# A change to a kernel

A Trainium2 kernel in raw Bass. Each change is traced through the code before it is run; then its result is given, and at the end why.

## The inputs

From the reference program:

~~~python
D_MODEL = 1024
BATCH = 1
SEQ = 256
DEPTH = 1
A_HEADS = 8
A_HEAD_DIM = 64
A_WIDTH = A_HEADS * A_HEAD_DIM
DILATED_PATTERNS = ((128, 1), (512, 4), (2048, 16))
BAND_BLOCK = 128
B_HEADS = 4
QK_NOPE_DIM = 128
QK_ROPE_DIM = 64
QK_HEAD_DIM = QK_NOPE_DIM + QK_ROPE_DIM
V_HEAD_DIM = 128
Q_LORA_RANK = 256
KV_LORA_RANK = 256
B_WIDTH = B_HEADS * V_HEAD_DIM
ROPE_THETA = 10000.0
Q_BLOCK = 128
MIX_WIDTH = A_WIDTH + B_WIDTH
IN_PROJ_WIDTH = 3 * A_WIDTH + Q_LORA_RANK + KV_LORA_RANK + QK_ROPE_DIM
NUM_BUCKETS = 32
MAX_DISTANCE = 2048
N_EXPERTS = 32
TOP_K = 4
D_FF = D_MODEL
SWIGLU_LIMIT = 7.0
SWIGLU_ALPHA = 1.702
EXPERT_BLOCK = 256
RMS_EPS = 1e-6
kernel_name = 'hybrid_dilated_mla_moe_block'
_drawn_inputs = setup_inputs
def setup_inputs(seed: int = 0) -> dict:
    key = jax.random.key(seed)
    ks = jax.random.split(key, 20)
    f32 = jnp.float32
    def nrm(k, shape, scale):
        return jax.random.normal(k, shape, f32) * scale
    def gain(k, shape):
        return 1.0 + 0.02 * jax.random.normal(k, shape, f32)
    L = DEPTH
    return {
        'x': nrm(ks[0], (BATCH, SEQ, D_MODEL), 1.0),
        'attn_norm_g': gain(ks[1], (L, D_MODEL)),
        'w_in': nrm(ks[2], (L, D_MODEL, IN_PROJ_WIDTH), D_MODEL ** -0.5),
        'a_q_norm_g': gain(ks[3], (L, A_HEAD_DIM)),
        'a_k_norm_g': gain(ks[4], (L, A_HEAD_DIM)),
        'rel_bias': nrm(ks[5], (NUM_BUCKETS, A_HEADS), 0.5),
        'q_a_norm_g': gain(ks[6], (L, Q_LORA_RANK)),
        'w_q_b': nrm(ks[7], (L, Q_LORA_RANK, B_HEADS * QK_HEAD_DIM), Q_LORA_RANK ** -0.5),
        'kv_a_norm_g': gain(ks[8], (L, KV_LORA_RANK)),
        'w_kv_b': nrm(ks[9], (L, KV_LORA_RANK, B_HEADS * (QK_NOPE_DIM + V_HEAD_DIM)), KV_LORA_RANK ** -0.5),
        'b_q_norm_g': gain(ks[10], (L, QK_HEAD_DIM)),
        'b_k_norm_g': gain(ks[11], (L, QK_HEAD_DIM)),
        'w_out': nrm(ks[12], (L, MIX_WIDTH, D_MODEL), MIX_WIDTH ** -0.5),
        'ffn_norm_g': gain(ks[13], (L, D_MODEL)),
        'router_w': nrm(ks[14], (L, D_MODEL, N_EXPERTS), D_MODEL ** -0.5),
        'router_b': nrm(ks[15], (L, N_EXPERTS), 0.01),
        'w_gate_up': nrm(ks[16], (L, N_EXPERTS, D_MODEL, 2 * D_FF), D_MODEL ** -0.5),
        'b_gate_up': nrm(ks[17], (L, N_EXPERTS, 2 * D_FF), 0.02),
        'w_down': nrm(ks[18], (L, N_EXPERTS, D_FF, D_MODEL), D_FF ** -0.5),
        'b_down': nrm(ks[19], (L, N_EXPERTS, D_MODEL), 0.02),
    }
def setup_inputs(seed=0):
    import zlib
    import numpy as np
    out = dict(_drawn_inputs(seed))
    spreads = {}
    factors = {'attn_norm_g': 3.108,
     'a_q_norm_g': 2.935,
     'a_k_norm_g': 6.662,
     'q_a_norm_g': 4.427,
     'b_q_norm_g': 3.984,
     'b_k_norm_g': 4.424,
     'b_gate_up': 5.194,
     'b_down': 21.341,
     'kv_a_norm_g': 3.209,
     'ffn_norm_g': 2.863,
     'router_b': 10.185}
    for name, (base, spread) in spreads.items():
        noise = np.random.default_rng([zlib.crc32(name.encode()), seed]).standard_normal(out[name].shape)
        drawn = base * np.exp(spread * noise) if base else spread * noise
        out[name] = jnp.asarray(drawn.astype(out[name].dtype))
    for name, factor in factors.items():
        out[name] = (out[name] * factor).astype(out[name].dtype)
    return out
~~~

## The kernel

This version passes the check below. Parts that the changes do not touch are left out, as marked.

~~~python
from contextlib import ExitStack
import numpy as np
import concourse.bass as bass
from concourse import mybir
F32 = mybir.dt.float32
BF16 = mybir.dt.bfloat16
I32 = mybir.dt.int32
ALU = mybir.AluOpType
ACT = mybir.ActivationFunctionType
AX = mybir.AxisListType.X
P = 128
SEQ, D = 256, 1024
TT = SEQ // P
KD = D // P
# ... lines 15 to 22 left out
EXPERTS, TOP_K, FF = 32, 4, 1024
# ... lines 24 to 33 left out
NCHUNK, DCHUNK = 4, 2
def constants():
    eye = np.eye(P, dtype=np.float32)
    iota = np.tile(np.arange(1, 65, dtype=np.float32), (P, 1))
    before = np.triu(np.ones((P, P), np.float32), 1)
# ... lines 39 to 55 left out
    count = sum(((d >= 0) & (d <= w) & (d % r == 0)).astype(np.float32) for w, r in ((128, 1), (512, 4), (2048, 16)))
    onehot = (bucket[None, :] == np.arange(BUCKETS)[:, None]).astype(np.float32)
    lnc = np.where(count > 0, np.log(np.maximum(count, 1)), NEG).astype(np.float32)
# ... lines 59 to 62 left out
class Steps:
    def __init__(self, sem, names):
        self.sem, self.names, self.next = sem, list(names), 0
# ... lines 66 to 68 left out
    def done(self, name, instruction):
        assert self.names[self.next] == name, (self.names[self.next], name)
        self.next += 1
        instruction.then_inc(self.sem, 1)
def layer_kernel(nc, x, attn_norm_g, w_in, a_q_norm_g, a_k_norm_g, rel_bias, q_a_norm_g, w_q_b, kv_a_norm_g,
                 w_kv_b, b_q_norm_g, b_k_norm_g, w_out, ffn_norm_g, router_w, router_b, w_gate_up, b_gate_up,
                 w_down, b_down, c_all, c_rel, out):
    with ExitStack() as ctx:
        def sb(name, shape, dt=F32):
            return ctx.enter_context(nc.sbuf_tensor(name, shape, dt))
        def sem(name):
            return ctx.enter_context(nc.semaphore(name))
        ring = sb("ring", [P, 2 * KD * 2 * FF])
        dring = sb("dring", [P, 2 * KD * D])
        GU = [ring[:, b * KD * 2 * FF:(b + 1) * KD * 2 * FF].rearrange("p (k n) -> p k n", k=KD) for b in range(2)]
# ... lines 84 to 127 left out
        before, ones = gu_flat[:, 640:768], gu_flat[:, 768:896]
# ... lines 129 to 131 left out
        def chunks_of(g, chunks=NCHUNK, groups=GROUPS):
# ... lines 133 to 210 left out
        table_in = R[0:EXPERTS, 320:320 + 3 * MORE]
        tdist = R[0:EXPERTS, 400:400 + MORE]
        tlow = R[0:EXPERTS, 440:440 + MORE]
        table = R[:, 480:480 + 3 * MORE]
        pairs = R[:, 560:561]
        PAIR = 2 * SLOT
        y_out = ring[:, 0:2 * D].rearrange("p (t n) -> p t n", t=TT)
        bank = [ctx.enter_context(nc.psum_tensor(f"bank{i}", [P, HALF], F32)) for i in range(8)]
        jobs = [("gA", "dve", "gA")]
        jobs += [(f"xT0{g}", "dve", f"xT0{g}") for g in range(2)] + [(n, "act", n) for n in ("pC0", "pE0", "pK0")]
        jobs += [("rel", "dve", "rel")]
        jobs += [(f"xT1{g}", "dve", f"xT1{g}") for g in range(2)] + [(n, "act", n) for n in ("pC1", "pE1", "pK1")]
        jobs += [("gB", "dve", "gB"), ("cT0", "dve", "cT0")]
        first_done = ("gA", "xT00", "xT01", "rel", "pC0", "pE0", "pK0", "xT10", "xT11", "gB", "cT0", "pC1", "pE1", "pK1")
        jobs += [(f"{n}0", "act", f"{n}0") for n in ("qba", "qbb", "kva", "kvb")]
        jobs += [("cT1", "dve", "cT1"), ("pQ0", "act", "pQ0")]
        jobs += [(f"{n}1", "act", f"{n}1") for n in ("qba", "qbb", "kva", "kvb", "pQ")]
        jobs += [("pV0", "act", "pV0")]
        for t in range(2):
            jobs += [(f"tnq{t}", "dve", f"tnq{t}"), (f"tnk{t}", "act", f"tnk{t}"),
                     (f"trq{t}", "act", f"trq{t}"), (f"trk{t}", "act", f"trk{t}"),
                     (f"taq{t}", "dve", f"taq{t}"), (f"tak{t}", "act", f"tak{t}")]
        heads_of = {"s0e": (0, [0, 2, 4, 6]), "s0o": (0, [1, 3, 5, 7]), "s0x": (0, [8, 10]), "s0y": (0, [9, 11]),
                    "s1a": (1, [0, 2]), "s1b": (1, [1, 3]), "s1c": (1, [4, 6]), "s1d": (1, [5, 7]),
                    "s1e": (1, [8, 10]), "s1f": (1, [9, 11])}
        place_of = {(t, h): (n, j) for n, (t, hs) in heads_of.items() for j, h in enumerate(hs)}
        jobs += [(n, "dve", f"s{t}h{hs[-1]}") for n, (t, hs) in heads_of.items()]
        jobs += [("pV1", "act", "pV1")]
        jobs += [(f"P0{g}", "act", f"P0{g}") for g in range(3)]
        jobs += [("vA0", "act", "vA0"), ("vB0", "dve", "vB0")]
        jobs += [(f"P1{g}", "dve" if g % 2 else "act", f"P1{g}") for g in range(6)]
        jobs += [("vA1", "act", "vA1"), ("vB1", "dve", "vB1")]
        tail = {"oP00": 0, "oP01": 1, "hT00": 4, "oP10": 2, "hT01": 5, "oP11": 3, "lg0": 4, "hT10": 5, "rank0": 4, "lg1": 5, "hT11": 4, "rank1": 5}
        bank_at = [n % 8 for n in range(len(jobs))] + [(len(jobs) + n) % 8 for n in tail.values()]
        ps_gate, ps_up, ps_a, ps_b = (bank[(len(jobs) + n) % 8] for n in range(4, 8))
        jobs += [(n, "dve", n if n[:4] != "rank" else f"posr{n[4]}") for n in tail]
        tail_done = ("oP00", "oP01", "hT00", "oP10", "hT01", "oP11a", "lg0", "hT10", "rank0", "oP11", "hT11", "lg1", "rank1")
        job_at = {n: i for i, (n, _, _) in enumerate(jobs)}
        def bank_of(name):
            return bank[bank_at[job_at[name]]]
        y_acc = [[bank_of(f"oP{t}{h}") for h in range(2)] for t in range(TT)]
        pe_steps, dve_steps, act_steps, pool_steps = sem("pe_steps"), sem("dve_steps"), sem("act_steps"), sem("pool_steps")
        PE = Steps(pe_steps, list(first_done) + [n for n, _, _ in jobs[:-len(tail)] if n not in first_done] + list(tail_done) + ["cnt", "cum", "gateT", "table"])
        ACTS = Steps(act_steps,
                     ["sqx0", "sqx1"]
                     + [f"{n}{t}" for t in range(2) for n in ("pC", "pE", "pK", "sqc", "sqc_b", "sqe")]
                     + [f"{n}0" for n in ("qba", "qbb", "kva", "kvb", "sqq", "sqk", "pQ", "sqa")]
                     + [f"{n}1" for n in ("qba", "qbb", "kva", "kvb", "sqq", "sqk", "pQ", "sqa")]
                     + ["pV0"]
                     + [f"{n}{t}" for t in range(2) for n in ("tnk", "trq", "trk", "tak")]
                     + [f"e0{h}" for h in range(12)] + [f"e1{h}" for h in range(8)] + ["P00", "P01", "P02"]
                     + [f"e1{h}" for h in range(8, 12)] + ["pV1", "vA0", "P10", "P12", "P14", "vA1"]
                     + ["sq2_00", "sq2_01", "hn0", "sq2_10", "exp0", "sq2_11", "hn1", "exp1"])
        DVE = Steps(dve_steps,
                    ["gA", "xT00", "xT01", "rx0", "rel", "xT10", "xT11", "rx1", "rc0", "gB", "ga", "gb", "cT0", "rc1", "cT1"]
                    + [f"{n}{t}" for t in range(2) for n in ("sumq", "rq", "sumk", "addk", "rk", "sumA", "rAq", "rAk", "nscale", "kpe", "kscale")]
                    + [f"{n}{t}" for t in range(2) for n in ("tnq", "taq")]
                    + [f"s0h{h}" for h in range(0, 4)] + ["max00"] + [f"s0h{h}" for h in range(4, 8)] + ["max01"]
                    + [f"s0h{h}" for h in range(8, 12)] + ["max02"]
                    + [f"s1h{h}" for h in range(0, 4)] + ["max10", "rden0"] + [f"s1h{h}" for h in range(4, 8)] + ["max11", "rden10"]
                    + [f"s1h{h}" for h in range(8, 12)] + ["max12", "rden11", "n12", "n13", "vB0", "rden12", "n14", "n15"]
                    + ["P11", "P13", "P15", "vB1"]
                    + ["low", "low4", "first0"]
                    + ["oP00", "y_seed00", "oP01", "hT00", "r20", "y_seed01", "oP10", "hT01", "y_seed10", "x_zero0", "x_zero1", "lg0"]
                    + [f"{n}0" for n in ("max8_", "top", "nm1_", "rep", "mask")]
                    + ["hT10", "posr0", "sel00", "oP11", "hT11", "r21", "lg1"]
                    + [f"{n}1" for n in ("max8_", "top", "nm1_", "rep", "mask")]
                    + ["posr1", "sel01", "y_seed11", "cnt", "x1", "x2", "x3"]
                    + [f"{n}{t}" for t in range(2) for n in ("gm", "gden", "grd", "gate")]
                    + ["cum", "td", "tge", "tlt", "tA", "tR", "tE"]
                    + ["table", "pairsum", "turns_fetch", "turns_less",
                       "slots_e", "main_e", "first_m", "first"])
        POOL = Steps(pool_steps,
                     ["half", "px0", "px1"]
                     + [f"{n}{t}" for t in range(2) for n in ("pc", "gk", "kc", "ks1", "ks2", "kadd")]
                     + [f"{n}{t}" for t in range(2) for n in ("gq", "qc", "qs1", "qs2", "qadd", "pq", "pk", "pa")]
                     + ["n00", "n01", "n02", "n10", "n11", "zero_y", "zero_G", "p20", "p21"])
        ld = {n: sem("ld_" + n) for n in ("x0", "x1", "g_attn", "gains", "ident", "const", "wCK0", "wCK1", "wCK2", "wCK4", "wCK6", "wQ", "wV", "lora", "rel", "small", "wout0", "wout1",
                                          "bias_a", "b_gu", "b_dn", "gain_pk")}
        st_rev, st_bias = sem("st_rev"), sem("st_bias")
# ... lines 291 to 297 stand in the diff
        gate_ready, up_ready, upgate_ready = sem("gate_ready"), sem("up_ready"), sem("upgate_ready")
        sig_ready, h_ready = sem("sig_ready"), sem("h_ready")
        t_done, hT_ready = sem("t_done"), sem("hT_ready")
        y_ready, y_final, out_ready = sem("y_ready"), sem("y_final"), sem("out_ready")
        dn_last, y_last0, y_last1, out_dve = sem("dn_last"), sem("y_last0"), sem("y_last1"), sem("out_dve")
        dn_early = [sem(f"dn_early{n}") for n in range(3)]
        dn_end = [sem(f"dn_end{q}") for q in range(2)]
        SEL_OPS = 4
        def fill(t, c, n=1):
            return t[:, c * (KD // NCHUNK):(c + n) * (KD // NCHUNK), :]
        def gu_dram(e, c, n=1):
            w = w_gate_up[e] if isinstance(e, int) else w_gate_up[bass.ds(e, 1)].rearrange("a d f -> (a d) f")
            return w.rearrange("(p k) f -> p k f", k=KD)[:, c * (KD // NCHUNK):(c + n) * (KD // NCHUNK), :]
        def dn_dram(e, c):
            rows = FF // DCHUNK
            w = w_down[e] if isinstance(e, int) else w_down[bass.ds(e, 1)].rearrange("a d f -> (a d) f")
            return w[c * rows:(c + 1) * rows, :].rearrange("(p k) f -> p k f", p=P)
        def dn_whole(e):
            w = w_down[e] if isinstance(e, int) else w_down[bass.ds(e, 1)].rearrange("a d f -> (a d) f")
            return w.rearrange("(c p k) f -> p c k f", c=DCHUNK, p=P)
        def dn_fill(b, c):
            return DN[b][:, c * (KD // DCHUNK):(c + 1) * (KD // DCHUNK), :]
        SLABS = ((0, 1), (1, 1), (2, 2), (4, 2), (6, 2))
        block = ctx.enter_context(nc.Block())
        @block.sync
        def _(sp):
            w_rows = w_in[0].rearrange("(k p) n -> p k n", p=P)
            w_out_rows = w_out[0].rearrange("(k p) n -> p k n", p=P)
            sp.dma_start(xs[:, 0, :], x[0, 0:P, :]).then_inc(ld["x0"], 16)
            for k, n in SLABS:
                sp.dma_start(w_ce[:, k:k + n], w_rows[:, k:k + n, C_COL:IN_W]).then_inc(ld[f"wCK{k}"], 16)
                if k:
                    sp.dma_start(w_k[:, k:k + n], w_rows[:, k:k + n, 512:1024]).then_inc(ld[f"wCK{k}"], 16)
            sp.dma_start(xs[:, 1, :], x[0, P:SEQ, :]).then_inc(ld["x1"], 16)
            sp.dma_start(iota, c_all[:, P:P + 64]).then_inc(ld["const"], 16)
            sp.dma_start(eye3, c_all[:, P + 64:C_SMALL]).then_inc(ld["const"], 16)
            sp.dma_start(gu_flat[:, 0:C_ALL_W - C_SMALL], c_all[:, C_SMALL:]).then_inc(ld["const"], 16)
            sp.dma_start(wqb, w_q_b[0].rearrange("(k p) n -> p k n", p=P)).then_inc(ld["lora"], 16)
            sp.dma_start(wkvb, w_kv_b[0].rearrange("(k p) n -> p k n", p=P)).then_inc(ld["lora"], 16)
            sp.dma_start(w_q, w_rows[:, :, 0:512]).then_inc(ld["wQ"], 16)
            sp.dma_start(w_v, w_rows[:, :, 1024:1536]).then_inc(ld["wV"], 16)
            for j in range(4):
                sp.dma_start(b_gu[j * EXPERTS:(j + 1) * EXPERTS, :], b_gate_up[0][:, j * HALF:(j + 1) * HALF]).then_inc(ld["b_gu"], 16)
            sp.dma_start(w_out_sb[0], w_out_rows[:, :, 0:HALF]).then_inc(ld["wout0"], 16)
            sp.dma_start(w_out_sb[1], w_out_rows[:, :, HALF:D]).then_inc(ld["wout1"], 16)
            for g, done in ((3, "pE1"), (0, "pK1"), (1, "pQ1")):
                sp.wait_ge(pe_steps, PE.at(done))
                for c in chunks_of(g):
                    sp.dma_start(fill(GU[0], c), gu_dram(0, c)).then_inc(gu_loaded[0][c], 16)
            for g in range(GROUPS):
                if g == 0:
                    sp.wait_ge(dve_steps, DVE.at("max12"))
                if g == 2:
                    sp.wait_ge(pe_steps, PE.at("pV1"))
                    for c in chunks_of(2):
                        sp.dma_start(fill(GU[0], c), gu_dram(0, c)).then_inc(gu_loaded[0][c], 16)
                    sp.wait_ge(pe_steps, PE.at("vB1"))
                for c in chunks_of(g):
                    sp.dma_start(fill(GU[1], c), gu_dram(1, c)).then_inc(gu_loaded[1][c], 16)
            def first_down(b, c, q):
                k = slice(2 * q, 2 * q + 2)
                sp.dma_start(dn_fill(b, c)[:, k, :], dn_dram(b, c)[:, k, :]).then_inc(dn_loaded[b], 16)
            first_down(1, 0, 1)
            sp.wait_ge(pe_steps, PE.at("oP10"))
            first_down(0, 0, 0)
            first_down(0, 0, 1)
            sp.wait_ge(pe_steps, PE.at("oP11a"))
            first_down(0, 1, 0)
            sp.wait_ge(pe_steps, PE.at("oP11"))
            first_down(0, 1, 1)
            first_down(1, 1, 1)
            sp.wait_ge(pe_steps, PE.at("lg1"))
            first_down(1, 0, 0)
            sp.wait_ge(dve_steps, DVE.at("y_seed11"))
            first_down(1, 1, 0)
            def expert(slot):
                if isinstance(slot, int):
                    return slot
# ... lines 376 to 390 stand in the diff
                    else:
# ... lines 392 to 398 stand in the diff
                sp.wait_ge(dn_used, i * (2 * DCHUNK) + 2 * DCHUNK)
                for q in range(2):
                    k = 2 * q
                    sp.dma_start(dn_fill(1, 1)[:, k:k + 2, :], dn_dram(e[1], 1)[:, k:k + 2, :]).then_inc(dn_end[q], 16)
            fetch(0)
# ... lines 404 to 410 stand in the diff
                for h in range(2):
                    sp.wait_ge(out_ready if h == 0 else out_dve, t + 1)
                    half = slice(h * HALF, (h + 1) * HALF)
                    sp.dma_start(out[0, t * P:(t + 1) * P, half], y_out[:, t, half]).then_inc(st_out, 16)
            sp.wait_ge(st_out, 16 * 2 * TT)
        @block.tensor
        def _(pe):
            def begin(name):
                n = job_at[name]
                last_here = [m for m in range(n) if bank_at[m] == bank_at[n]][-1:]
                for m in last_here:
                    _, engine, step = jobs[m]
                    if engine == "dve":
                        pe.wait_ge(dve_steps, DVE.at(step))
                    else:
                        pe.wait_ge(act_steps, ACTS.at(step))
                return bank_of(name)
            pe.wait_ge(ld["ident"], 16)
            pe.wait_ge(ld["g_attn"], 16)
            b = begin("gA")
            PE.done("gA", nc.tensor.transpose(b[:, 0:8], gr_a, ident[0:8, 0:8]))
            def turn_in(t):
                pe.wait_ge(ld[f"x{t}"], 16)
                for g in range(2):
                    b = begin(f"xT{t}{g}")
                    for j in range(4):
                        last = nc.tensor.transpose(b[:, j * P:(j + 1) * P], xs[:, t, (4 * g + j) * P:(4 * g + j + 1) * P], ident)
                    PE.done(f"xT{t}{g}", last)
            def project(name, t, w, n):
                b = begin(name)
                for k in range(KD):
                    last = nc.tensor.matmul(b[:, 0:n], xT[:, k, t * P:(t + 1) * P], w[:, k, :], start=k == 0, stop=k == KD - 1)
                PE.done(name, last)
            def latent(t):
                pe.wait_ge(dve_steps, DVE.at(f"cT{t}"))
                for name, k0, w, n0, n in (("qba", 0, wqb, 0, 384), ("qbb", 0, wqb, 384, 384), ("kva", 2, wkvb, 0, 512), ("kvb", 2, wkvb, 512, 512)):
                    b = begin(f"{name}{t}")
                    for k in range(2):
                        last = nc.tensor.matmul(b[:, 0:n], cT[:, k0 + k, t * P:(t + 1) * P], w[:, k, n0:n0 + n], start=k == 0, stop=k == 1)
                    PE.done(f"{name}{t}", last)
            def slab(t, k0, n, banks):
                pe.wait_ge(ld[f"wCK{k0}"], 32)
                for k in range(k0, k0 + n):
                    if k % 4 == 0:
                        pe.wait_ge(dve_steps, DVE.at(f"xT{t}{k // 4}"))
                    for name, w in ((f"pC{t}", w_ce[:, k, 0:CE_HALF]), (f"pE{t}", w_ce[:, k, CE_HALF:CE_W]), (f"pK{t}", w_k[:, k, :])):
                        last = nc.tensor.matmul(banks[name][:, 0:w.shape[-1]], xT[:, k, t * P:(t + 1) * P], w, start=k == 0, stop=k == KD - 1)
                        if k == KD - 1:
                            PE.done(name, last)
            def turn_latent(t):
                b = begin(f"cT{t}")
                pe.wait_ge(act_steps, ACTS.at(f"pE{t}"))
                for j in range(4):
                    last = nc.tensor.transpose(b[:, j * P:(j + 1) * P], pr[:, t, C_COL + j * P:C_COL + (j + 1) * P], ident)
                PE.done(f"cT{t}", last)
            turn_in(0)
            banks = {n: begin(n) for n in ("pC0", "pE0", "pK0")}
            for k0, n in SLABS:
                slab(0, k0, n, banks)
                if k0 == 2:
                    b = begin("rel")
                    pe.wait_ge(ld["rel"], 32)
                    PE.done("rel", nc.tensor.matmul(b[0:A_HEADS, 0:384], rel_sb, rel_tab[:, 0:384], start=True, stop=True))
            turn_in(1)
            banks = {n: begin(n) for n in ("pC1", "pE1", "pK1")}
            for k0, n in SLABS:
                slab(1, k0, n, banks)
                if k0 == 2:
                    pe.wait_ge(ld["gains"], 16 * GAIN_DMAS)
                    b = begin("gB")
                    PE.done("gB", nc.tensor.transpose(b[:, 0:16], gr, ident[0:16, 0:16]))
                if k0 == 4:
                    turn_latent(0)
            pe.wait_ge(ld["lora"], 32)
            latent(0)
            turn_latent(1)
            pe.wait_ge(ld["wQ"], 16)
            project("pQ0", 0, w_q, 512)
            latent(1)
            project("pQ1", 1, w_q, 512)
# ... lines 491 to 564 left out
                else:
                    pe.wait_ge(act_steps, ACTS.at(f"P1{j}"))
                for kt in range(2):
                    for h in (2 * j, 2 * j + 1):
                        last = nc.tensor.matmul(b[64 * (h % 2):64 * (h % 2) + 64, j * P:(j + 1) * P], value(h, kt), turned(h, kt),
                                                start=kt == 0, stop=kt == 1)
            PE.done("vA1", last)
            b = begin("vB1")
            pe.wait_ge(act_steps, ACTS.at("P14"))
            pe.wait_ge(dve_steps, DVE.at("P15"))
            for h in range(8, 12):
                for kt in range(2):
                    last = nc.tensor.matmul(b[:, (h - 8) * P:(h - 7) * P], value(h, kt), turned(h, kt), start=kt == 0, stop=kt == 1)
            PE.done("vB1", last)
            def out_project(t, g):
                pe.wait_ge(ld[f"wout{g}"], 16)
                pe.wait_ge(act_steps, ACTS.at(f"vA{t}"))
                pe.wait_ge(dve_steps, DVE.at(f"vB{t}"))
                b = begin(f"oP{t}{g}")
                PE.done(f"oP{t}{g}", out_part(b, t, g, range(KD)))
            def out_part(b, t, g, ks):
                for k in ks:
                    last = nc.tensor.matmul(b[:, :], mixT[:, k, t * P:(t + 1) * P], w_out_sb[g][:, k, :], start=k == 0, stop=k == KD - 1)
                return last
            def turn_x(t, g):
                pe.wait_ge(dve_steps, DVE.at(f"oP{t}{g}"))
                turn(f"hT{t}{g}", [xs[:, t, (4 * g + j) * P:(4 * g + j + 1) * P] for j in range(4)])
            def logits(t, ks, b):
                for k in ks:
                    if k % 4 == 0:
                        pe.wait_ge(dve_steps, DVE.at(f"hT{t}{k // 4}"))
                    last = nc.tensor.matmul(b[:, 0:EXPERTS], h2T[:, k, t * P:(t + 1) * P], w_router[:, k, :], start=k == 0, stop=k == KD - 1)
                return last
            out_project(0, 0)
            out_project(0, 1)
            turn_x(0, 0)
            out_project(1, 0)
            turn_x(0, 1)
            b_last = begin("oP11")
            PE.done("oP11a", out_part(b_last, 1, 1, range(0, 4)))
            pe.wait_ge(ld["small"], 32)
            b = begin("lg0")
            PE.done("lg0", logits(0, range(KD), b))
            turn_x(1, 0)
            out_part(b_last, 1, 1, range(4, 6))
            b = begin("rank0")
            pe.wait_ge(dve_steps, DVE.at("mask0"))
            PE.done("rank0", nc.tensor.matmul(b[:, 0:EXPERTS], before, mask[:, 0, :], start=True, stop=True))
            PE.done("oP11", out_part(b_last, 1, 1, range(6, KD)))
            b_lg1 = begin("lg1")
            logits(1, range(0, 4), b_lg1)
            turn_x(1, 1)
            def gather(blocks=range(KD), tiles=range(TT), zeroed=False):
                for k in blocks:
                    o = (ps_a if k < KD // 2 else ps_b)[:, (k % 4) * PAIR:(k % 4 + 1) * PAIR]
                    for t in tiles:
                        last = nc.tensor.matmul(o, hn[:, t, k * P:(k + 1) * P], sel[:, t, :], start=t == 0 and not zeroed, stop=t == TT - 1,
                                                skip_group_check=zeroed)
                return last
            pe.wait_ge(dve_steps, DVE.at("sel00"))
            pe.wait_ge(act_steps, ACTS.at("hn0"))
            gather(range(0, 4), (0,), zeroed=True)
            PE.done("lg1", logits(1, range(4, KD), b_lg1))
            gather(range(4, KD), (0,), zeroed=True)
            b = begin("rank1")
            nc.tensor.matmul(b[:, 0:EXPERTS], ones, mask[:, 0, :], start=True, stop=False)
            pe.wait_ge(dve_steps, DVE.at("mask1"))
            PE.done("rank1", nc.tensor.matmul(b[:, 0:EXPERTS], before, mask[:, 1, :], start=False, stop=True))
            pe.wait_ge(dve_steps, DVE.at("sel01"))
            pe.wait_ge(act_steps, ACTS.at("hn1"))
            gather(range(0, 4), (1,), zeroed=True).then_inc(xet_done, 1)
            gather(range(4, KD), (1,), zeroed=True).then_inc(xet_done, 1)
            def scatter():
                for t in range(TT):
                    for h in range(2):
                        nc.tensor.matmul(y_acc[t][h][:, :], GT[:, t * P:(t + 1) * P], y_sb[:, h, :],
                                         start=False, stop=False, skip_group_check=True)
            def add_bias(b):
                for u, ps in enumerate((ps_gate, ps_up)):
                    for h in range(2):
# ... lines 645 to 656 stand in the diff
                            for h in range(2):
# ... lines 658 to 663 stand in the diff
                    n = i * 2 + b
                    gate_up(i, b, range(0, 1))
                    if first and b == 0:
                        pe.wait_ge(xet_ready, 2)
                        nc.tensor.matmul(cnt_ps, mask[:, 0, :], ones[:, 0:1], start=True, stop=False)
                        PE.done("cnt", nc.tensor.matmul(cnt_ps, mask[:, 1, :], ones[:, 0:1], start=False, stop=True))
                    gate_up(i, b, range(1, 2))
                    pe.wait_ge(onehot_ready, n + 1)
                    add_bias(b)
                    if first and b == 0:
                        pe.wait_ge(dve_steps, DVE.at("x3"))
                        PE.done("cum", nc.tensor.matmul(cum_ps, before[0:EXPERTS, 0:EXPERTS], extra[0:EXPERTS, :], start=True, stop=True))
                    gate_up(i, b, range(2, 3))
                    if first and b == 0:
                        pe.wait_ge(dve_steps, DVE.at("gate1"))
                        for t in range(TT):
                            last = nc.tensor.transpose(gate_ps[:, t * P:(t + 1) * P], gate[:, t, :], ident)
                        PE.done("gateT", last)
                        pe.wait_ge(dve_steps, DVE.at("tE"))
                        PE.done("table", nc.tensor.matmul(table_ps, ones[0:EXPERTS, :], table_in, start=True, stop=True))
                    gate_up(i, b, range(3, 4))
                    if b == 0:
                        if first:
                            pe.wait_ge(dve_steps, DVE.at("table"))
                            pe.wait_ge(ld["b_dn"], 16)
                        pe.wait_ge(y_ready, n + 1)
                        scatter()
                        pe.wait_ge(sel_ready, i * 2 + 1)
                        for t in range(TT):
                            last = nc.tensor.transpose(ps_b[:, t * P:(t + 1) * P], selG[:, t, :], ident)
                        last.then_inc(gt_done, 1)
                    else:
                        pe.wait_ge(y_ready, n + 1)
                        pe.wait_ge(gt_ready, i + 1)
                        pe.wait_ge(sel_ready, i * 2 + 2)
                        gather(range(0, 4)).then_inc(xet_done, 1)
                        gather(range(4, KD)).then_inc(xet_done, 1)
                    pe.wait_ge(h_ready, n + 1)
                    for c in range(4):
                        last = nc.tensor.transpose(ps_gate[:, c * P:(c + 1) * P], g_sb[:, c * P:(c + 1) * P], ident)
                    last.then_inc(t_done, 1)
                    pe.wait_ge(hT_ready, n + 1)
                    if b == 1:
                        pe.wait_ge(xet_ready, i * 2 + 3)
                    pe.wait_ge(dn_loaded[b], 64 if isinstance(i, int) else (i + 5) * 16)
                    for c in range(DCHUNK):
                        for k in range(4):
                            o = k * P + c * SLOT
                            for h in range(2):
                                last = nc.tensor.matmul(ps_a[64 * h:64 * h + 64, :], hT[:, o:o + SLOT], DN[b][:, c * 4 + k, h * HALF:(h + 1) * HALF],
                                                        start=c == 0 and k == 0, stop=c == DCHUNK - 1 and k == 3)
                        last.then_inc(dn_used, 1)
            cnt_ps, cum_ps, table_ps = ps_b[0:EXPERTS, 0:1], ps_b[0:EXPERTS, 8:9], ps_b[:, 64:64 + 3 * MORE]
            gate_ps = ps_a[0:EXPERTS, 0:SEQ]
            pe.wait_ge(ld["b_gu"], 64)
# ... lines 719 to 728 stand in the diff
                        pe.wait_ge(sel_ready, i * 2 + 1)
                        for t in range(TT):
                            last = nc.tensor.transpose(ps_b[:, t * P:(t + 1) * P], selG[:, t, :], ident)
                        last.then_inc(gt_done, 1)
                    if b == 1:
                        down_last(i, 0, 0, ps_a, hT)
                    pe.wait_ge(h_ready, n + 1)
                    for c in range(4):
                        last = nc.tensor.transpose(ps_gate[:, c * P:(c + 1) * P], g_sb[:, c * P:(c + 1) * P], ident)
                    last.then_inc(t_done, 1)
                    if b == 0:
                        pe.wait_ge(hT_ready, n + 1)
                down_last(i, 0, 1, ps_a, hT).then_inc(dn_last, 1)
                pe.wait_ge(gt_ready, i + 1)
                pe.wait_ge(hT_ready, i * 2 + 2)
                down_last(i, 1, 0, ps_b, hT_last)
                down_last(i, 1, 1, ps_b, hT_last).then_inc(dn_last, 1)
            def down_last(i, b, c, ps, h_sb):
                if (b, c) != (1, DCHUNK - 1):
                    pe.wait_ge(dn_early[b * DCHUNK + c], 16)
                for k in range(4):
                    if (b, c) == (1, DCHUNK - 1) and k % 2 == 0:
                        pe.wait_ge(dn_end[k // 2], 16)
                    o = k * P + c * SLOT
                    for h in range(2):
                        last = nc.tensor.matmul(ps[64 * h:64 * h + 64, :], h_sb[:, o:o + SLOT], DN[b][:, c * 4 + k, h * HALF:(h + 1) * HALF],
                                                start=c == 0 and k == 0, stop=c == DCHUNK - 1 and k == 3)
                return last
            pair_of_experts(0, True)
            pe.wait_ge(dve_steps, DVE.at("turns_less"))
            turns_less = pe.value_load(turns[0:1, 0:1], min_val=EXPERTS // 2 - 1, max_val=(EXPERTS + MAX_MORE) // 2 - 1)
            with pe.Fori(1, turns_less) as i:
                pair_of_experts(i, False)
            last_pair(turns_less)
            for h, copied in ((0, y_last0), (1, y_last1)):
                pe.wait_ge(copied, 2)
                for t in range(TT):
                    nc.tensor.matmul(y_acc[t][h][:, :], GT[:, t * P:(t + 1) * P], y_sb[:, h, :],
                                     start=False, stop=True, skip_group_check=True).then_inc(y_final, 1)
        @block.scalar
        def _(act):
            def own(name):
                act.wait_ge(act_steps, ACTS.at(name))
            act.dma_start(ident, c_all[:, 0:P]).then_inc(ld["ident"], 16)
            act.dma_start(gr_a, attn_norm_g[0].rearrange("(k p) -> k p", p=P)).then_inc(ld["g_attn"], 16)
            act.dma_start(w_k[:, 0:1], w_in[0].rearrange("(k p) n -> p k n", p=P)[:, 0:1, 512:1024]).then_inc(ld["wCK0"], 16)
            def square_x(t):
                act.wait_ge(ld[f"x{t}"], 16)
                ACTS.done(f"sqx{t}", nc.scalar.activation(sq[:, 0:D], xs[:, t, :], ACT.Square, scale=float(D) ** -0.5, accum_out=r_x[:, t:t + 1]))
                own(f"sqx{t}")
            square_x(0)
            act.dma_start(rel_tab, c_rel[:, :]).then_inc(ld["rel"], 16)
            act.dma_start(rel_sb, rel_bias[:, :]).then_inc(ld["rel"], 16)
            for at, g, n in ((0, ffn_norm_g, 8), (8, q_a_norm_g, 2), (10, kv_a_norm_g, 2)):
                act.dma_start(gr[at:at + n, :], g[0].rearrange("(k p) -> k p", p=P)).then_inc(ld["gains"], 16)
            for at, g in ((12, a_q_norm_g), (13, a_k_norm_g)):
                act.dma_start(gr[at:at + 1, :].rearrange("p (h n) -> p h n", h=2),
                              g[0:1, :].unsqueeze(1).to_broadcast([1, 2, A_DIM])).then_inc(ld["gains"], 16)
            for at, g in ((14, b_q_norm_g), (15, b_k_norm_g)):
                act.dma_start(gr[at:at + 1, :], g[0:1, 0:NOPE]).then_inc(ld["gains"], 16)
            act.dma_start(gq_rope, b_q_norm_g[0:1, NOPE:QK_DIM].to_broadcast([P, ROPE])).then_inc(ld["gains"], 16)
            act.dma_start(gk_rope, b_k_norm_g[0:1, NOPE:QK_DIM].to_broadcast([P, ROPE])).then_inc(ld["gains"], 16)
            act.dma_start(router_bias[:, :], router_b[0:1, :].to_broadcast([P, EXPERTS])).then_inc(ld["small"], 16)
            act.dma_start(w_router, router_w[0].rearrange("(k p) e -> p k e", p=P)).then_inc(ld["small"], 16)
            act.wait_ge(dve_steps, DVE.at("rel"))
            act.dma_start(dram_rev[:, :], rel_rev).then_inc(st_rev, 16)
            def scaled(name, o, n, r):
                act.wait_ge(pe_steps, PE.at(name))
                ACTS.done(name, nc.scalar.activation(o, bank_of(name)[:, 0:n], ACT.Copy, scale=r))
            def first_parts(t):
                act.wait_ge(pool_steps, POOL.at(f"px{t}"))
                scaled(f"pC{t}", pr[:, t, C_COL:C_COL + CE_HALF], CE_HALF, r_x[:, t:t + 1])
                scaled(f"pE{t}", pr[:, t, C_COL + CE_HALF:IN_W], CE_HALF, r_x[:, t:t + 1])
                scaled(f"pK{t}", pr[:, t, 512:1024], 512, r_x[:, t:t + 1])
            def square_latent(t):
                own(f"pE{t}")
                for g, n in ((0, "sqc"), (1, "sqc_b")):
                    ACTS.done(f"{n}{t}", nc.scalar.activation(sq[:, 0:LORA], pr[:, t, C_COL + g * LORA:C_COL + (g + 1) * LORA], ACT.Square,
                                                              scale=float(LORA) ** -0.5, accum_out=r_c[:, t, g:g + 1]))
                    own(f"{n}{t}")
# ... lines 809 to 893 left out
            def pair_of_experts(i):
                for b in range(2):
# ... lines 896 to 903 left out
                    act.wait_ge(dn_used, (n + 1) * DCHUNK)
# ... lines 905 to 926 left out
            with act.Fori(1, turns_less) as i:
# ... lines 928 to 930 left out
        def _(dve):
# ... lines 932 to 1144 left out
            DVE.done("turns_fetch", V.tensor_scalar(turns[0:1, 1:2], pairs[0:1], float(EXPERTS // 2 - 2), None, ALU.add))
# ... lines 1146 to 1161 left out
            def hidden(n):
                dve.wait_ge(gu_used, (n + 1) * NCHUNK)
# ... lines 1164 to 1185 left out
            with dve.Fori(1, turns_less) as i:
# ... lines 1187 to 1196 left out
        def _(pool):
# ... lines 1198 to 1250 left out
            def slot_expert(n):
                if isinstance(n, int):
# ... lines 1253 to 1260 left out
            def pair_of_experts(i):
                for b in range(2):
                    select(b, i * 2 + (b + 2))
                for b in range(2):
                    e = slot_expert(i * 2 + (b + 2))
                    pool.wait_ge(gu_used, i * (2 * NCHUNK) + (b + 1) * NCHUNK)
# ... lines 1267 to 1270 left out
            with pool.Fori(1, turns_less) as i:
# ... lines 1272 to 1294 left out
~~~

## The check

Each version is built for the chip and then run in the instruction-level simulator with its race detector on. The run must end, and the outputs must be finite and agree with the reference within bounds. A version can fail by a data race, a semaphore race, a deadlock, NaN or inf, wrong values, a read of memory that it has not written, or a refusal by the build. The simulator fills memory that was never written with NaN and refuses most reads of bytes that still belong to an earlier tile.

## Change 1, to the kernel above

~~~diff
--- before.py
+++ after.py
@@ -291,7 +291,9 @@
         st_out = sem("st_out")
         gu_loaded = [[sem(f"gu_loaded{b}{c}") for c in range(NCHUNK)] for b in range(2)]
         dn_loaded = [sem(f"dn_loaded{b}") for b in range(2)]
-        gu_used, dn_used = sem("gu_used"), sem("dn_used")
+        gu_whole = [sem(f"gu_whole{b}") for b in range(2)]
+        gu_last = [[sem(f"gu_last{b}{c}") for c in range(NCHUNK // 2)] for b in range(2)]
+        gu_used, dn_used, gu_first = sem("gu_used"), sem("dn_used"), sem("gu_first")
         select_steps, sel_ready, onehot_ready = sem("select_steps"), sem("sel_ready"), sem("onehot_ready")
         xet_done, xet_ready = sem("xet_done"), sem("xet_ready")
         gt_done, gt_ready = sem("gt_done"), sem("gt_ready")
@@ -376,15 +378,22 @@
                 return sp.value_load(slot_e[0:1, bass.ds(slot, 1)], min_val=0, max_val=EXPERTS - 1)
             def fetch_gate_up(i, b):
                 e = expert(i * 2 + (b + 2))
-                n = 1 if isinstance(i, int) else 2
-                for c in range(0, NCHUNK, n):
+                n = i + 1 if isinstance(i, int) else NCHUNK
+                if n == 1:
+                    for k in range(6):
+                        if k == 0:
+                            sp.wait_ge(gu_first, b + 1)
+                        else:
+                            sp.wait_ge(gu_used, b * NCHUNK + k // 2 + 1)
+                        sp.dma_start(GU[b][:, k:k + 1, :], gu_dram(e, 0, 3)[:, k:k + 1, :]).then_inc(gu_whole[b], 16)
+                for c in range(3 if n == 1 else 0, NCHUNK, n):
                     sp.wait_ge(gu_used, i * (2 * NCHUNK) + (b * NCHUNK + c + n))
-                    sp.dma_start(fill(GU[b], c, n), gu_dram(e, c, n)).then_inc(gu_loaded[b][c - c % 2], 16)
+                    sp.dma_start(fill(GU[b], c, n), gu_dram(e, c, n)).then_inc(gu_whole[b], 16)
                 return e
             def fetch(i):
                 for b in range(2):
                     e = fetch_gate_up(i, b)
-                    if isinstance(i, int):
+                    if isinstance(i, int) and i == 0:
                         for c in range(DCHUNK):
                             sp.wait_ge(dn_used, i * (2 * DCHUNK) + (b * DCHUNK + c + 1))
                             sp.dma_start(dn_fill(b, c), dn_dram(e, c)).then_inc(dn_loaded[b], 16)
@@ -392,7 +401,11 @@
                         sp.wait_ge(dn_used, i * (2 * DCHUNK) + (b + 1) * DCHUNK)
                         sp.dma_start(DN[b].rearrange("p (c k) n -> p c k n", c=DCHUNK), dn_whole(e)).then_inc(dn_loaded[b], 16)
             def fetch_last(i):
-                e = [fetch_gate_up(i, b) for b in range(2)]
+                e = [expert(i * 2 + (b + 2)) for b in range(2)]
+                for b in range(2):
+                    for c in range(0, NCHUNK, 2):
+                        sp.wait_ge(gu_used, i * (2 * NCHUNK) + (b * NCHUNK + c + 2))
+                        sp.dma_start(fill(GU[b], c, 2), gu_dram(e[b], c, 2)).then_inc(gu_last[b][c // 2], 16)
                 for n, (b, c) in enumerate(((0, 0), (0, 1), (1, 0))):
                     sp.wait_ge(dn_used, i * (2 * DCHUNK) + n + 1)
                     sp.dma_start(dn_fill(b, c), dn_dram(e[b], c)).then_inc(dn_early[n], 16)
@@ -404,7 +417,8 @@
             sp.wait_ge(dve_steps, DVE.at("turns_less"))
             turns_fetch = sp.value_load(turns[0:1, 1:2], min_val=EXPERTS // 2 - 2, max_val=(EXPERTS + MAX_MORE) // 2 - 2)
             sp.wait_ge(dve_steps, DVE.at("main_e"))
-            with sp.Fori(1, turns_fetch) as i:
+            fetch(1)
+            with sp.Fori(2, turns_fetch) as i:
                 fetch(i)
             fetch_last(turns_fetch)
             for t in range(TT):
@@ -645,12 +659,15 @@
                         rows = slice((2 * u + h) * EXPERTS, (2 * u + h + 1) * EXPERTS)
                         nc.tensor.matmul(ps[64 * h:64 * h + 64, :], onehot[rows, b, :], b_gu[rows, :], start=False, stop=False,
                                          tile_position=(rows.start, 64 * h))
-            def gate_up(i, b, pieces):
+            def gate_up(i, b, pieces, last_turn=False):
                 for c in pieces:
                     if isinstance(i, int):
                         pe.wait_ge(gu_loaded[b][c], 16)
-                    elif c % 2 == 0:
-                        pe.wait_ge(gu_loaded[b][c], (i + 2) * 16)
+                    elif last_turn:
+                        if c % 2 == 0:
+                            pe.wait_ge(gu_last[b][c // 2], 16)
+                    elif c == 0:
+                        pe.wait_ge(gu_whole[b], (i + 6) * 16)
                     pe.wait_ge(xet_ready, i * 2 + (1 if c < NCHUNK // 2 else 2))
                     for k in range(c * KD // NCHUNK, (c + 1) * KD // NCHUNK):
                         for u, ps in enumerate((ps_gate, ps_up)):
@@ -658,6 +675,8 @@
                                 last = nc.tensor.matmul(ps[64 * h:64 * h + 64, :], xeT[:, k, b * SLOT:(b + 1) * SLOT],
                                                         GU[b][:, k, u * FF + h * HALF:u * FF + (h + 1) * HALF],
                                                         start=k == 0, stop=k == KD - 1)
+                        if isinstance(i, int) and k == 0:
+                            last.then_inc(gu_first, 1)
                     last.then_inc(gu_used, 1)
             def pair_of_experts(i, first):
                 for b in range(2):
@@ -719,10 +738,10 @@
             def last_pair(i):
                 for b in range(2):
                     n = i * 2 + b
-                    gate_up(i, b, range(0, 2))
+                    gate_up(i, b, range(0, 2), True)
                     pe.wait_ge(onehot_ready, n + 1)
                     add_bias(b)
-                    gate_up(i, b, range(2, 4))
+                    gate_up(i, b, range(2, 4), True)
                     if b == 0:
                         pe.wait_ge(y_ready, n + 1)
                         scatter()
~~~

### Trace

1. The diff, hunk by hunk.
 - Semaphores: adds `gu_whole` (2), `gu_last` (2x2) and `gu_first`.
 - `fetch_gate_up`: turn 0 becomes six one-row DMAs plus chunk 3, turn 1 uses chunk size 2, and register turns use one whole DMA. All of them increment `gu_whole[b]` and write `GU[b]`.
 - `fetch`: the two-part down fetch is kept for turn 0 only. Turn 1 takes the `dn_whole` branch into `DN[b]`.
 - `fetch_last`: gate/up goes in halves to `gu_last[b][c // 2]`.
 - Fetch loop: `fetch(1)` is peeled and `sp.Fori` starts at 2.
 - `gate_up` on the PE: waits on `gu_loaded` (turn 0), `gu_last` (last turn) or `gu_whole[b] >= (i + 6) * 16`. It adds a `gu_first` increment.
 - `last_pair`: passes `True`.

2. Semaphores. Seven are added. The printed lists give 4 step semaphores, 22 loads, 3 stores, 8 `gu_loaded`, 2 `dn_loaded` and some thirty others, under the 256 on the core, of which some are reserved. Closed.

3. Turn 0 overwrite order. Does any row of `GU[b]` get overwritten before the PE has read it? KD = 8 and NCHUNK = 4, so chunk c holds k = 2c and 2c+1.
 - Row 0 waits on `sp.wait_ge(gu_first, b + 1)`. The PE increments this on the fourth matmul of k = 0, the last reader of row 0. b=0 gives 1 and b=1 gives 2.
 - Rows 1 to 5 wait for `b * NCHUNK + k // 2 + 1`: row 1 at 1, rows 2 and 3 at 2, rows 4 and 5 at 3 for b=0, and 4 more for b=1. Each count comes from the last matmul of that row's chunk, and matmuls complete in program order.
 - Chunk 3 runs from `range(3, 4, 1)` and waits for b*4 + 4.
 All rows are guarded. The `gu_first` increment sits on the k = 0 matmul and the `gu_used` increment on the k = 1 matmul, so no instruction gets both.

4. Shapes. `gu_dram(e, 0, 3)` spans rows 0 to 5, and `[:, k:k+1, :]` stays inside for k up to 5. Source and destination are both [128, 1, 2048], DRAM to SBUF from SP, with no cast. Legal.

5. Count of `gu_whole[b]` after turn 0: six DMAs give 96 and chunk 3 gives 112. At i = 1 the PE waits for `(i + 6) * 16` = 112, the full total. No later increment can help reach it early: the c=0 DMA of `fetch(1)` waits for `gu_used` = 1*8 + b*4 + 2, which is 10 for b=0. The PE reaches that only after passing its 112 wait. Trip i = 1 closes.

6. `fetch(1)`. Here i is a Python int, so `n = i + 1` = 2 and the loop is `range(0, 4, 2)`, giving c = 0 and c = 2: two DMAs per buffer, each `.then_inc(gu_whole[b], 16)`. For b=0 they are issued at `gu_used` 10 and 12, for b=1 at 14 and 16. The total goes 112, 128, 144.

7. Trip i = 2 on the PE: `pe.wait_ge(gu_whole[b], (i + 6) * 16)` asks for 128. Does that cover both DMAs? The total is 144, so 128 is one DMA short. This wait is made only at `c == 0`, and c = 1, 2 and 3 take no load wait of their own. The other wait in the function is `xet_ready`, which concerns gathered activations, not weights.
 Either DMA can supply the sixteen counts: all of c=0, all of c=2, or a mixture of engine completions. For this wait, nothing orders the two DMAs' increments. The second issue waits for `gu_used` 12, a PE count, not for the first DMA's semaphore. The Trainium skill says completion is not FIFO per issuing engine and that with two DMAs in flight on one semaphore an intermediate value does not tell which bytes have landed. So the 128 wait can be met by different increments.

8. Does some other path order the c=2 DMA before the PE's trip 2? A path needs a wait on SP after the DMA's completion, or a PE wait on something behind it. SP goes on to the `dn_used` wait and `dn_whole` without waiting on `gu_whole`. The PE's wait on `dn_loaded[b]` comes after the gate/up matmuls and counts a different DMA. There is no ordering path. The matmuls for k = 4 to 7 read the bytes that c=2 writes (or k = 0 to 3 those of c=0), so an unordered read follows from the same wait.

9. Later trips. `fetch(2)` uses n = 4: one DMA waiting for `gu_used` 2*8 + b*4 + 4, total 160. Trip i = 3 waits for 144, already reached by `fetch(1)`, so the whole DMA of that turn is not waited for at all. A middle trip i = 8 waits for 224, while `fetch(7)` ends at 240. The count stays one DMA behind through the loop. The loop runs: `turns_less` is at least 15, so trip 2 always happens.

10. Remaining places.
 - `dn_loaded[b]`: 64 from the first loads, 32 from `fetch(0)` (96 = (1+5)*16), then 16 from `fetch(1)` in the `else` branch (112 = (2+5)*16). Consistent.
 - `fetch_last`: each `gu_last` semaphore gets one DMA and a wait for 16. The writes wait for i*8 + b*4 + c + 2. Consistent.
 - `fetch(1)` takes experts 4 and 5 as integers through `return slot`. Whether `slot_e[4]` and `slot_e[5]` hold the same numbers depends on left-out lines, so no verdict rests on it.
 - Deadlock: the loop waits are no higher than the totals, and SP's waits follow PE progress. None seen.

11. Forecast. The certain fault is the wait for 128 at i = 2 with two unordered 16-count DMAs leading to 144. It has two faces: the wait that either DMA's increments can meet, and the weight reads behind it that one of the DMAs may still be writing. The wait stands in front of the matmuls in program order, so the semaphore race is met first and the data race is second. Wrong values would be a consequence, not the first finding. The build has no visible reason to refuse. Expected result: failure by a semaphore race, with a data race on `GU[b]` as the close alternative.

Verdict before the run: it fails with a semaphore race (chance of passing: 4 in 100).

### Result

The version failed with a semaphore race.

~~~text
SemaphoreRace: PE (I-2367) waits for semaphore $139 gu_whole0 >= 128, which can be met by SP (I-151) (incremented it to 128) and also by SP (I-153) (incremented it to 144): on hardware the wait may pass after either.
~~~

## Trying a fix

Step 7 found this fault: the message's PE wait `gu_whole0 >= 128` is its trip 2 wait, and I-151 and I-153, reaching 128 and 144, are the two halves of `fetch(1)`. The repair must ask 112 in trip 1 and one DMA more afterwards, keeping the halves.

~~~diff
--- before.py
+++ after.py
@@ -662,5 +662,5 @@
             def gate_up(i, b, pieces, last_turn=False):
                 for c in pieces:
-                    if isinstance(i, int):
+                    if isinstance(i, int) and i == 0:
                         pe.wait_ge(gu_loaded[b][c], 16)
                     elif last_turn:
@@ -668,5 +668,5 @@
                             pe.wait_ge(gu_last[b][c // 2], 16)
                     elif c == 0:
-                        pe.wait_ge(gu_whole[b], (i + 6) * 16)
+                        pe.wait_ge(gu_whole[b], (i + (6 if isinstance(i, int) else 7)) * 16)
                     pe.wait_ge(xet_ready, i * 2 + (1 if c < NCHUNK // 2 else 2))
                     for k in range(c * KD // NCHUNK, (c + 1) * KD // NCHUNK):
@@ -676,5 +676,5 @@
                                                         GU[b][:, k, u * FF + h * HALF:u * FF + (h + 1) * HALF],
                                                         start=k == 0, stop=k == KD - 1)
-                        if isinstance(i, int) and k == 0:
+                        if isinstance(i, int) and i == 0 and k == 0:
                             last.then_inc(gu_first, 1)
                     last.then_inc(gu_used, 1)
@@ -725,5 +725,5 @@
                     if b == 1:
                         pe.wait_ge(xet_ready, i * 2 + 3)
-                    pe.wait_ge(dn_loaded[b], 64 if isinstance(i, int) else (i + 5) * 16)
+                    pe.wait_ge(dn_loaded[b], 64 if isinstance(i, int) and i == 0 else (i + 5) * 16)
                     for c in range(DCHUNK):
                         for k in range(4):
@@ -777,5 +777,6 @@
             pe.wait_ge(dve_steps, DVE.at("turns_less"))
             turns_less = pe.value_load(turns[0:1, 0:1], min_val=EXPERTS // 2 - 1, max_val=(EXPERTS + MAX_MORE) // 2 - 1)
-            with pe.Fori(1, turns_less) as i:
+            pair_of_experts(1, False)
+            with pe.Fori(2, turns_less) as i:
                 pair_of_experts(i, False)
             last_pair(turns_less)
~~~

Trip 1 is peeled and waits for 112; trip 2 waits for 144, both halves, and trip 3 for 160, so each count is the full total and the next fetch waits behind it. The peeled trip keeps the `dn_loaded` count of 96, and `gu_first` still rises in turn 0 alone. The remaining risk is the integer experts 4 and 5 in `fetch(1)`, which rest on left-out lines, or a second fault the first one hid. Chance of passing: 88 in 100.

The patched version passed the check.

The run confirms the corrected counts in simulation; the patched version was not run on a chip. The patch cures the fault: trip 2's wait now covers both halves. It adds some order: chunks 0 and 1 of trip 2 read only the first half, yet they wait for the second as well. It gives up one pass of the PE's register loop, now unrolled. The "must" in the sentence before the diff is too strong for the trips after trip 1: a separate semaphore for turn 1, or one whole DMA in turn 1, could also serve. No hunk was tested alone.

## Why change 1 failed

A wait on a shared count proves that the DMAs it counts have landed only when every increment that it does not count is ordered after the wait or after the counted increments. The second half of `fetch(1)` is ordered after neither, and the PE reads that half too; the Trainium skill's DMA page says completion is not FIFO per issuing engine, so a chip could read stale weights too. Before the change, each half's even `gu_loaded` semaphore gained exactly one DMA per later turn, matching `(i + 2) * 16`.

The trace in hindsight. The forecast was right. Step 7 decided it, and step 9 extends it: the later waits stay one DMA behind, and these numbers recount. Step 10 left experts 4 and 5 open because they rest on left-out lines; the patched version still fetches them as integers and passes, so the slots likely hold those numbers for this input. The data race on `GU[b]`, named second, was not reported; the patched version does not have it, since its wait covers the full total.

To carry over. When a change alters how many DMAs a turn puts on one semaphore, recount the total after each turn against the consumer's wait in the trip that reads it, in the trips after a peeled turn as well as in the peeled one.
